# A change to a kernel

A Trainium2 kernel in Tile. Each change is traced through the code before it is run; then its result is given, and at the end why.

## The inputs

From the reference program:

~~~python
D_MODEL = 1024
BATCH = 1
SEQ = 512
DEPTH = 1
GRID_W = 64
CTX_LEN = 256
DN_HEADS = 8
DN_HEAD_DIM = 128
DN_WIDTH = DN_HEADS * DN_HEAD_DIM
SHORT_CONV = 5
CHUNK = 64
POOL_GROUPS = 4
POOL_WINDOWS = (2, 4, 8, 16)
POOL_WIDTH = D_MODEL
POOL_GROUP_DIM = POOL_WIDTH // POOL_GROUPS
D_MIX = DN_WIDTH + POOL_WIDTH
PROJ_SIZES = (3 * DN_WIDTH, 4 * DN_HEADS, DN_WIDTH, POOL_WIDTH, POOL_WIDTH)
D_PROJ = sum(PROJ_SIZES)
PROJ_SPLITS = tuple(int(s) for s in np.cumsum(PROJ_SIZES)[:-1])
EPS = 1e-6
DEPTH_2 = 2
N_HEADS = 8
HEAD_DIM = 64
ATTN_WIDTH = N_HEADS * HEAD_DIM
CONV_CH = 512
CONV_K = 31
D_FF = 2816
D_PLE = 256
Q_BLOCK = 128
FFN_RES = 0.5
Q0 = 0
K0 = Q0 + ATTN_WIDTH
V0 = K0 + ATTN_WIDTH
F0 = V0 + ATTN_WIDTH
C0 = F0 + N_HEADS
GA0 = C0 + 2 * CONV_CH
GC0 = GA0 + D_MODEL
IN_COLS = GC0 + D_MODEL
_drawn_inputs = setup_inputs
def setup_inputs(seed=0):
    out = dict(first_inputs(seed))
    for name, value in second_inputs(seed + 1).items():
        if name != "x":
            out[name + "_2"] = value
    return out
def setup_inputs(seed=0):
    import zlib
    import numpy as np
    out = dict(_drawn_inputs(seed))
    spreads = {}
    factors = {'ctx': 3.077, 'c_ctx': 3.66, 'b_mod': 4.848, 'conv_b_2': 3.861, 'g_ple_2': 5.145}
    for name, (base, spread) in spreads.items():
        noise = np.random.default_rng([zlib.crc32(name.encode()), seed]).standard_normal(out[name].shape)
        drawn = base * np.exp(spread * noise) if base else spread * noise
        out[name] = __import__('jax').numpy.asarray(drawn.astype(out[name].dtype))
    for name, factor in factors.items():
        out[name] = (out[name] * factor).astype(out[name].dtype)
    return out
~~~

## The kernel

This version passes the check below. Parts that the changes do not touch are left out, as marked.

~~~python
import numpy as np
from contextlib import ExitStack
import concourse.bass as bass
import concourse.tile as tile
from concourse import mybir
F32 = mybir.dt.float32
F32R = mybir.dt.float32r
AF = mybir.ActivationFunctionType
ALU = mybir.AluOpType
PSUM = bass.MemoryType.PSUM
P = 128
S = 512
D = 1024
KD = D // P
FF = 2816
NFF = FF // P
HALF = NFF // 2
GRP = 8
UNIT = 4
AHEAD = 3
ENG2 = dict(pe="v", dup="a", pt="vv")
BANKS2 = (4, 4)
TAPS0 = 12
TAPSV = 8
GATES0 = 1
FILL = (3, 4, 3, 0, 1, 2, 1, 2)
TAPS1 = (1, 1, 2, 1)
TAPS2 = 12
CONV_AT = 5
NEG = -float(2 ** 100)
EPS = 1e-6
# ... lines 32 to 34 left out
        def ffn(a, b):
            for half in range(2):
                for j in range(half * HALF, half * HALF + HALF):
                    for base in (0, FF):
                        o.extend((a, l, k * P, base + j * P) for k in range(KD))
                for m in range(KD):
                    o.extend((b, l, j * P, m * P) for j in range(half * HALF, half * HALF + HALF))
# ... lines 42 to 66 left out
def pack(order, arrays):
    ng = -(-len(order) // GRP)
    out = np.zeros((ng, P, GRP, P), np.float32)
    for i, (name, l, r, c) in enumerate(order):
        out[i // GRP, :, i % GRP, :] = arrays[name][l, r:r + P, c:c + P]
    return out.reshape(ng, P, GRP * P)
class Stream:
    def __init__(self, tc, pool, dram, order, whole=()):
        self.tc, self.nc, self.pool, self.dram, self.order, self.whole = tc, tc.nc, pool, dram, order, whole
        self.i = 0
        self.units = {}
        self.raw = {}
    def _load(self, u):
# ... lines 80 to 83 left out
        if g not in self.raw:
            self.raw = {g: self.pool.tile([P, GRP * P], F32, tag="wraw", name="wraw", bufs=3)}
# ... lines 86 to 91 left out
        hi = self.pool.tile([P, UNIT * P], F32R, tag="whi", name="whi", bufs=3)
        lo = self.pool.tile([P, UNIT * P], F32R, tag="wlo", name="wlo", bufs=3)
# ... lines 94 to 97 left out
    def get(self, key, n=1):
        assert self.order[self.i] == key, (self.i, self.order[self.i], key)
        u = self.i // UNIT
        assert (self.i + n - 1) // UNIT == u
        self._load(u)
        self._load(u + 1)
        self.units.pop(u - 1, None)
        hi, lo = self.units[u]
        o = (self.i % UNIT) * P
        self.i += n
        return hi[:, o:o + n * P], None if lo is None else lo[:, o:o + n * P]
    def group(self, dst):
        assert self.i % GRP == 0
        self.nc.sync.dma_start(dst, self.dram[self.i // GRP])
        self.i += GRP
class K:
    pass
def make_consts(tc, kk, cpool):
    nc = tc.nc
    kk.ident = cpool.tile([P, P], F32, name="ident")
    nc.gpsimd.memset(kk.ident, 0.0)
    nc.gpsimd.affine_select(out=kk.ident, in_=kk.ident, compare_op=ALU.not_equal, fill=1.0, base=0,
                            pattern=[[-1, P]], channel_multiplier=1)
    kk.ones = {}
    for n in (1024, 512):
        t = cpool.tile([P, P], F32, name=f"ones{n}")
        nc.vector.memset(t, 1.0 / n)
        kk.ones[n] = t
    kk.epsb = cpool.tile([P, 1], F32, name="epsb")
    nc.vector.memset(kk.epsb, EPS)
    kk.identr = cpool.tile([P, P], F32R, name="identr")
    nc.vector.tensor_copy(kk.identr, kk.ident)
def mm3(nc, ps, w, x, start, stop):
    wh, wl = w
    xh, xl = x
    nc.tensor.matmul(ps, lhsT=wh, rhs=xh, start=start, stop=False)
    nc.tensor.matmul(ps, lhsT=wh, rhs=xl, start=False, stop=False)
    nc.tensor.matmul(ps, lhsT=wl, rhs=xh, start=False, stop=stop)
def split_scaled(nc, hi, lo, src, scale):
    nc.scalar.activation(hi, src, AF.Copy, scale=scale)
    nc.vector.scalar_tensor_tensor(lo, src, scale, hi.bitcast(F32), op0=ALU.mult, op1=ALU.subtract)
def split(nc, hi, lo, src):
    nc.scalar.copy(hi, src)
    nc.vector.tensor_tensor(lo, src, hi.bitcast(F32), op=ALU.subtract)
def par_col(par, po, name, l, m, j=0):
    o = po[name][0] + (l * po[name][1] + m) * po[name][2] + j
    return par[:, o:o + 1]
def block2(tc, kk, W, h, xp, x0, sq0, p_t, par, out_t):
    nc = tc.nc
    with ExitStack() as ctx:
        cp = ctx.enter_context(tc.tile_pool(name="b2c", bufs=1))
        mp = ctx.enter_context(tc.tile_pool(name="b2m", bufs=1))
        gp = ctx.enter_context(tc.tile_pool(name="b2g", bufs=1))
        tp = ctx.enter_context(tc.tile_pool(name="b2t", bufs=1))
        sp = ctx.enter_context(tc.tile_pool(name="b2s", bufs=1))
        acc = ctx.enter_context(tc.tile_pool(name="b2a", bufs=BANKS2[0], space=PSUM))
        aux = ctx.enter_context(tc.tile_pool(name="b2u", bufs=BANKS2[1], space=PSUM))
        NB = 6
        CV = ("gh8", "gl8", "gh9", "gl9", "gh10", "gl10", "cy0", "cy1")
        po = kk.paroff
        def pcol(name, l, m, j=0):
            return par_col(par, po, name, l, m, j)
        def tmp(name="t", shape=(P, S), dt=F32):
            return tp.tile(list(shape), dt, tag="t", name=name, bufs=NB)
        def psum(name):
            return acc.tile([P, S], F32, tag="acc", name=name)
        def paux(name, shape=(P, S)):
            return aux.tile(list(shape), F32, tag="aux", name=name)
        qk2 = [[[cp.tile([66, S], F32R, name=f"{n}2{b}{i}") for n in "qk"] for i in range(2)] for b in range(2)]
# ... lines 167 to 171 left out
        maskr = cp.tile([P, P], F32R, name="maskr")
        mt = tmp("mt", (P, P))
        nc.gpsimd.memset(mt, 0.0)
        nc.gpsimd.affine_select(out=mt, in_=mt, compare_op=ALU.is_ge, fill=NEG, base=0,
                                pattern=[[-1, P]], channel_multiplier=1)
# ... lines 177 to 180 left out
        def mtile(i, name, dt=F32R):
            return mp.tile([P, S], dt, tag=f"m{i}", name=name)
        def prep(m, gname, l, alt=False):
            if alt:
                nx[0][m], nx[1][m] = mtile(2 * m, f"nh{m}"), mtile(2 * m + 1, f"nl{m}")
            else:
                nx[0][m] = xp.tile([P, S], F32R, tag=f"xh{m}", name=f"xh{m}")
                nx[1][m] = xp.tile([P, S], F32R, tag=f"xl{m}", name=f"xl{m}")
            split_scaled(nc, nx[0][m], nx[1][m], h[m], pcol(gname, l, m))
            sumsq(m)
            if m == KD - 1:
                xh[:], xl[:] = nx[0], nx[1]
        def sumsq(m):
            if m == 0:
                st.sq = tmp("sq")
                nc.scalar.activation(st.sq, h[m], AF.Square)
            else:
                t = tmp("sqm")
                nc.scalar.activation(t, h[m], AF.Square)
                nc.vector.tensor_tensor(st.sq, st.sq, t, op=ALU.add)
        def rstd(dst, ps, rows=P):
            s = tmp("rs")[:, :dst.shape[-1]]
            nc.scalar.activation(s, ps, AF.Sqrt, bias=kk.epsb)
            nc.vector.reciprocal(dst, s)
            nc.vector.scalar_tensor_tensor(s, dst, -0.5, dst, op0=ALU.mult, op1=ALU.mult)
            nc.vector.scalar_tensor_tensor(s, ps, EPS, s, op0=ALU.add, op1=ALU.mult)
            nc.vector.scalar_tensor_tensor(dst, s, 1.5, dst, op0=ALU.add, op1=ALU.mult)
        def norm(sq=None, n=1024):
            sq = st.sq if sq is None else sq
            ps = paux("ssps")
            nc.tensor.matmul(ps, lhsT=kk.ones[n], rhs=sq, start=True, stop=True)
            R = cp.tile([P, S], F32, tag="R", name="R", bufs=2)
            rstd(R, ps)
            return R
        def proj(name, l, col, ps=None, k_n=KD, x=None):
            ps = psum("pj") if ps is None else ps
            x = (xh, xl) if x is None else x
            for k in range(k_n):
                w = W.get((name, l, k * P, col))
                mm3(nc, ps, w, (x[0][k], x[1][k]), k == 0, k == k_n - 1)
            return ps
        def proj_steps(ps, name, l, col):
            for k in range(KD):
                mm3(nc, ps, W.get((name, l, k * P, col)), (xh[k], xl[k]), k == 0, k == KD - 1)
                yield
        def token_sums(sq):
            ps = paux("ts", (P, 8))
            for t in range(4):
                nc.tensor.matmul(ps[:, 2 * t:2 * t + 2], lhsT=sq[:, t * P:t * P + P], rhs=kk.ones[1024][:, 0:2],
                                 start=True, stop=True)
            return ps[:, ::2]
        def token_rstd(r, v):
            s = sp.tile([P, 4], F32, tag="ts", name="ts", bufs=2)
            nc.scalar.activation(s, v, AF.Sqrt)
            nc.vector.reciprocal(r, s)
            nc.vector.scalar_tensor_tensor(s, r, -0.5, r, op0=ALU.mult, op1=ALU.mult)
            nc.vector.tensor_tensor(s, v, s, op=ALU.mult)
            nc.vector.scalar_tensor_tensor(r, s, 1.5, r, op0=ALU.add, op1=ALU.mult)
        def spread(r):
            ps = paux("spread")
            for t in range(4):
                nc.tensor.matmul(ps[:, t * P:t * P + P], lhsT=r[:, t:t + 1].to_broadcast([P, P]), rhs=kk.ident,
                                 start=True, stop=True)
            return ps
        def first_norm():
            v = [sp.tile([P, 4], F32, name=f"fv{i}") for i in range(2)]
            r = [sp.tile([P, 4], F32, name=f"fr{i}") for i in range(2)]
# ... lines 248 to 255 left out
            R = cp.tile([P, S], F32, tag="R", name="R", bufs=2)
            nc.scalar.copy(R, spread(r[1]))
            def scale_h():
                Rh = tmp("Rh")
                nc.scalar.copy(Rh, spread(r[0]))
                for m in range(KD):
                    nc.vector.tensor_tensor(h[m], h[m], Rh, op=ALU.mult)
            return R, scale_h
        def ffn(l, wi, wo, after, first=False):
            if first:
                R, scale_h = first_norm()
            else:
                R = norm()
            for half in range(2):
                gh, gl = [], []
                for jj in range(HALF):
# ... lines 272 to 280 left out
                    g1 = gp.tile([P, S], F32R, tag=f"gh{jj}", name=f"gh{jj}")
                    g2 = gp.tile([P, S], F32R, tag=f"gl{jj}", name=f"gl{jj}")
# ... lines 283 to 295 left out
        def gt(i, hl, name):
            return gp.tile([P, S], F32R, tag=f"g{hl}{i}", name=name)
        def mixer(l, after):
            R = norm()
# ... lines 300 to 324 left out
            def dup(dst, src):
                if ENG2["dup"] == "a":
                    nc.scalar.copy(dst, src)
                elif ENG2["dup"] == "p":
                    nc.gpsimd.tensor_copy(dst, src)
                else:
                    nc.vector.tensor_copy(dst, src)
            def glu(cb):
                pa = proj("w_in_2", l, 1544 + cb * P)
                pb = proj("w_in_2", l, 1544 + 512 + cb * P)
                a = gp.tile([P, S], F32, tag=CV[cb], name="ca")
                nc.vector.tensor_tensor(a, pa, R, op=ALU.mult)
                b = tmp("cg")
                nc.vector.tensor_tensor(b, pb, R, op=ALU.mult)
                nc.scalar.activation(b, b, AF.Sigmoid)
                nc.vector.tensor_tensor(a, a, b, op=ALU.mult)
                ca.append(a)
            def conv_steps():
                for cb in range(4):
                    yy = gp.tile([P, S], F32, tag=CV[4 + cb], name="cy")
                    nc.vector.tensor_scalar(yy, ca[cb], pcol("conv_w", l, cb, 30), pcol("conv_b", l, cb),
                                            op0=ALU.mult, op1=ALU.add)
                    yield
                    for j in range(29, -1, -1):
                        s = 30 - j
                        nc.vector.scalar_tensor_tensor(yy[:, s:], ca[cb][:, :S - s], pcol("conv_w", l, cb, j),
                                                       yy[:, s:], op0=ALU.mult, op1=ALU.add)
                        yield
                    y.append(yy)
            conv = conv_steps()
            done = [0]
            def taps(n):
                while n > 0 and done[0] < 31 * len(ca):
                    next(conv)
                    done[0] += 1
                    n -= 1
                if done[0] == 124:
                    next(conv, None)
            def heads(hp, qk1, filler):
                rr = [slice(64 * i, 64 * i + 64) for i in range(2)]
                def fill(n):
                    for _ in range(n):
                        next(filler, None)
                pp = [[], []]
                for qb in range(4):
# ... lines 370 to 378 left out
                    for i, ps in enumerate(pss):
                        o = ps[:, :n]
                        nc.tensor.matmul(ps[:, qs], lhsT=kk.identr, rhs=maskr, start=False, stop=True)
                        sm = sp.tile([P, 4], F32, tag="sm", name="sm", bufs=4)
                        nc.vector.tensor_reduce(sm[:, 0:1], o, axis=mybir.AxisListType.X, op=ALU.max, negate=True)
                        pe = cp.tile([P, n], F32, tag=f"pe{qb}", name="pe", bufs=2)
                        nc.scalar.activation(pe, o, AF.Exp, bias=sm[:, 0:1], accum_out=sm[:, 1:2])
                        nc.vector.reciprocal(sm[:, 2:3], sm[:, 1:2])
                        if ENG2["pe"] == "a":
                            nc.scalar.activation(pe, pe, AF.Copy, scale=sm[:, 2:3])
                        else:
                            nc.vector.tensor_scalar(pe, pe, sm[:, 2:3], None, op0=ALU.mult)
# ... lines 391 to 393 left out
                for kb in range(4):
                    n = S - kb * P
                    pts = []
                    for i in range(2):
# ... lines 398 to 404 left out
                        pts.append(t)
                    fill(FILL[4 + kb])
                    for i, r in enumerate(rr):
                        nc.tensor.matmul(po_[r, kb * P:], lhsT=vt[kb][:, hp * P + 64 * i:hp * P + 64 * i + 64], rhs=pts[i],
# ... lines 409 to 417 left out
            Rt = sp.tile([P, 8], F32, tag="Rt", name="Rt")
            rstd(Rt, pst)
            vps = [psum(f"v{t}") for t in range(4)]
            for k in range(KD):
                wh, wl = W.get(("w_in_2", l, k * P, 1024), 4)
                for t in range(4):
                    ts = slice(t * P, t * P + P)
                    nc.tensor.matmul(vps[t], lhsT=xh[k][:, ts], rhs=wh, start=k == 0, stop=False)
                    nc.tensor.matmul(vps[t], lhsT=xl[k][:, ts], rhs=wh, start=False, stop=False)
                    nc.tensor.matmul(vps[t], lhsT=xh[k][:, ts], rhs=wl, start=False, stop=k == KD - 1)
            vt = [mtile(t, f"vt{t}", F32) for t in range(4)]
            for t in range(4):
                nc.scalar.activation(vt[t], vps[t], AF.Copy, scale=Rt[:, 2 * t:2 * t + 1])
            taps(TAPSV)
            pf = proj("f_2", l, 0)
# ... lines 433 to 437 left out
            nc.scalar.activation(e, z, AF.Abs)
            nc.scalar.activation(e, e, AF.Exp, scale=-1.0)
            nc.scalar.activation(e, e, AF.Ln, bias=1.0)
            nc.vector.scalar_tensor_tensor(e, z, 0.0, e, op0=ALU.min, op1=ALU.subtract, reverse1=True)
            c = tmp("c")[0:72]
            nc.vector.tensor_tensor_scan(c, e, e, 0.0, op0=ALU.add, op1=ALU.max)
            cs.append(cp.tile([72, S], F32R, tag="cs", name="cs"))
# ... lines 445 to 447 left out
            def gate_steps(i):
                pg = psum("pj")
                yield from proj_steps(pg, "w_in_2", l, 2568 + i * P)
                g = tmp("ga")
                nc.vector.tensor_tensor(g, pg, R, op=ALU.mult)
                nc.scalar.activation(g, g, AF.Sigmoid)
                gates.append(g)
            def gate(i):
                for _ in gate_steps(i):
                    pass
            def first_gates():
                for i in range(GATES0):
                    yield from gate_steps(i)
# ... lines 461 to 516 left out
        def ple(l, after):
            R = norm()
            pr = [gp.tile([P, S], F32, tag=f"gh{8 + k}", name="pr") for k in range(2)]
# ... lines 520 to 549 left out
        v = sp.tile([P, 4], F32, name="lv")
        r = sp.tile([P, 4], F32, name="lr")
        nc.vector.tensor_scalar(v, token_sums(st.sq), EPS, None, op0=ALU.add)
        token_rstd(r, v)
        R = spread(r)
# ... lines 555 to 559 left out
def blocks(v, n):
    v = np.asarray(v)
    return np.ascontiguousarray(v.reshape(-1, n, P).transpose(2, 0, 1).reshape(P, -1))
def par_block2(a):
    cols, off, at = [], {}, 0
    def add(name, arr, nb, nj):
        nonlocal at
        cols.append(arr)
        off[name] = (at, nb, nj)
        at += arr.shape[1]
# ... lines 570 to 580 left out
def arrays2(a):
    f = np.zeros((2, D, P), np.float32)
    f[:, :, 0:8] = f[:, :, 64:72] = np.asarray(a["w_in_2"])[:, :, 1536:1544]
    r = {k: np.asarray(a[k]) for k in ("w_ff1_in_2", "w_ff1_out_2", "w_in_2", "w_attn_out_2", "w_conv_out_2", "w_out_2",
                           "w_ff2_in_2", "w_ff2_out_2", "w_ple_gate_2", "w_ple_proj_2")}
    r["f_2"] = f
    return r
NX = 512
NCX = 256
NT = NX + NCX
AX = mybir.AxisListType.X
NH = 8
AB_AT = 4
TILED = (1, 1, 0, 0)
LOADS = 'xxxxxxxxccwwwQQKKwwwQQKKww'
PAIRS = [[2 * i, 2 * i + 1, 2 * i + 8, 2 * i + 9] for i in range(4)]
MODACT = 1
STEPS = 'kzmpvcqwf'
BANKS = (3, 2, 3)
ENG = {'uc': 'a', 'ux': 'a', 'kN': 'a', 'vN': 'a', 'B': 'a', 'new': 'a', 'y1': 'a', 'O': 'a', 'y2': 'a', 'S': 'a', 'up': 'a', 'sq': 'v', 'fs': 'v'}
TAIL = ('g4', 'm', 'z', 'c', 'i0', 'd0', 'i1', 'g0', 'o0', 'd1', 'o1', 'f', 'i2', 'd2', 'o2', 'i3', 'd3', 'o3')
POOLS = (2, 4, 8, 16)
def order1():
    o = []
    def rows(name, col, n=KD, r=0):
        o.extend((name, 0, r + k * P, col) for k in range(n))
    def z(hd):
        rows("w_in", 3104 + hd * P)
    def mod(bs):
        for k in range(KD):
            o.extend(("w_mod", 0, k * P, b * P) for b in bs)
# ... lines 612 to 622 left out
    def pool_in(g):
        for e in range(2):
            rows("w_in", 4128 + (2 * g + e) * P)
# ... lines 626 to 644 left out
def arrays1(a):
    ab = np.zeros((1, D, P), np.float32)
    w = np.asarray(a["w_in"])
    ab[:, :, 0:32] = w[:, :, 3072:3104]
    return {"w_mod": np.asarray(a["w_mod"]), "ab": ab, "w_in": w,
            "pool_w": np.asarray(a["pool_w"]).reshape(1, D, 256), "w_out": np.asarray(a["w_out"])}
def par_block1(a):
    cols, off, at = [], {}, 0
    def add(name, arr):
        nonlocal at
        cols.append(np.asarray(arr, np.float32))
        off[name] = at
        at += arr.shape[1]
# ... lines 658 to 668 left out
def pool_counts():
    out = np.zeros((4, 8, 64), np.float32)
    for g, w in enumerate(POOLS):
        def n(m):
            i = np.arange(m)
            return np.clip(i - w // 2 + w, 0, m) - np.clip(i - w // 2, 0, m)
        out[g] = 1.0 / (n(8)[:, None] * n(64)[None, :])
    return out.reshape(4, 512)
def block1(tc, kk, W, h, xp, hp, xt, ctxt, par1, po, rcnt, prep2):
    nc = tc.nc
    with ExitStack() as ctx:
        cp = ctx.enter_context(tc.tile_pool(name="b1c", bufs=1))
        tp = ctx.enter_context(tc.tile_pool(name="b1t", bufs=1))
        sp = ctx.enter_context(tc.tile_pool(name="b1o", bufs=1))
        dp = ctx.enter_context(tc.tile_pool(name="b1d", bufs=2, space=bass.MemoryType.DRAM))
        acc = ctx.enter_context(tc.tile_pool(name="b1a", bufs=BANKS[0], space=PSUM))
        mis = ctx.enter_context(tc.tile_pool(name="b1m", bufs=BANKS[1], space=PSUM))
        chn = ctx.enter_context(tc.tile_pool(name="b1s", bufs=BANKS[2], space=PSUM))
        par = sp.tile([P, par1.shape[1]], F32, name="par1")
        nc.sync.dma_start(par, par1)
        def pcol(name, i=0, n=1):
            return par[:, po[name] + i:po[name] + i + n]
        def tmp(name="t", shape=(P, S), dt=F32):
            return tp.tile(list(shape), dt, tag="t", name=name, bufs=5)
        def scaled(key, dst, src, scale=None):
            if ENG[key] == "v":
                if scale is None:
                    nc.vector.tensor_copy(dst, src)
                else:
                    nc.vector.tensor_scalar(dst, src, scale, None, op0=ALU.mult)
            elif scale is None:
                nc.scalar.copy(dst, src)
            else:
                nc.scalar.activation(dst, src, AF.Copy, scale=scale)
        def pacc(name):
            return acc.tile([P, S], F32, tag="acc", name=name)
        def pchn(name):
            return chn.tile([P, S], F32, tag="chn", name=name)
        def pmis(name):
            return mis.tile([P, S], F32, tag="mis", name=name)
        def triangle(dst, op, fill, pattern, base=0, cm=1, init=0.0):
            nc.gpsimd.memset(dst, init)
            nc.gpsimd.affine_select(out=dst, in_=dst, compare_op=op, fill=fill, base=base,
                                    pattern=pattern, channel_multiplier=cm)
        cons = {}
        for d in range(2):
            t = tmp("tri", (P, P))
            triangle(t, ALU.is_ge, 0.0, [[1, P] if d == 0 else [-1, P]], cm=-1 if d == 0 else 1, init=1.0)
            cons["tri", d] = t
            m = tmp("m", (P, P))
            triangle(m, ALU.is_ge, NEG, [[1, P] if d == 0 else [-1, P]], cm=-1 if d == 0 else 1)
            mr = cp.tile([P, P], F32R, name=f"maskr{d}")
            nc.vector.tensor_copy(mr, m)
            cons["maskr", d] = mr
        for b in (16, 32, 64):
            g = 64 // b
            mk = cp.tile([P, P], F32, name=f"mk{b}")
            mv = mk.rearrange("p (g t b) -> p g t b", t=2, b=b)
            nc.gpsimd.memset(mk, -1.0)
            for t in range(2):
                lo = b if t == 0 else 0
                nc.gpsimd.affine_select(out=mv[:, :, t], in_=mv[:, :, t], compare_op=ALU.is_ge, fill=0.0, base=-lo,
                                        pattern=[[-2 * b, g], [0, b]], channel_multiplier=1)
                nc.gpsimd.affine_select(out=mv[:, :, t], in_=mv[:, :, t], compare_op=ALU.is_ge, fill=0.0, base=lo + b - 1,
                                        pattern=[[2 * b, g], [0, b]], channel_multiplier=-1)
            cons["mk", b] = mk
        onesm = cp.tile([P, P], F32, name="onesm")
        nc.vector.memset(onesm, 1.0)
        zs = sp.tile([80, 16], F32R, name="zsel")
        zt = tmp("zt", (80, 16))
        nc.gpsimd.memset(zt, 0.0)
        for base in (0, -64):
            nc.gpsimd.affine_select(out=zt, in_=zt, compare_op=ALU.not_equal, fill=1.0, base=base,
                                    pattern=[[-1, 16]], channel_multiplier=1)
        nc.vector.tensor_copy(zs, zt)
        DD = []
        for i in range(1):
            lt = cp.tile([112, 16, 16], F32, name=f"Lt{i}")
            nc.gpsimd.memset(lt, 0.0)
            xx = cp.tile([112, 16, 16], F32, name=f"Xx{i}")
            nc.gpsimd.memset(xx, 0.0)
            nc.gpsimd.affine_select(out=xx, in_=xx, compare_op=ALU.not_equal, fill=1.0, base=0,
                                    pattern=[[1, 16], [-1, 16]], channel_multiplier=0)
            DD.append((lt, xx))
        cm = sp.tile([P, 2 * KD + 30], F32, name="cm")
        nc.vector.memset(cm, 0.0)
        for i, nme in enumerate(("c", "cc")):
            nc.scalar.activation(cm[:, i:2 * KD:2], pcol(nme, 0, 8), AF.Silu)
        sum4 = sp.tile([P, 2], F32, name="sum4")
        nc.gpsimd.memset(sum4, 0.0)
        for base in range(0, -P, -32):
            nc.gpsimd.affine_select(out=sum4, in_=sum4, compare_op=ALU.not_equal, fill=1.0, base=base,
                                    pattern=[[-1, 2]], channel_multiplier=1)
        modv = sp.tile([P, 24, 2], F32, name="modv")
        def modulation(bs, tiled, tiles):
            ps = pacc("mod")
            n = P if tiled else 2
            for k in range(KD):
                w = tiles(k)
                if tiled:
                    o = k % 4 * 32
                    nc.tensor.matmul(ps[o:o + 32], lhsT=cm[:, 2 * k:2 * k + 32], rhs=w, start=k < 4, stop=k >= 4)
                else:
                    nc.tensor.matmul(ps[0:2], lhsT=cm[:, 2 * k:2 * k + 2], rhs=w, start=k == 0, stop=k == KD - 1)
            row = tmp("mrow")[0:n]
            with tc.high_priority():
# ... lines 775 to 778 left out
                for j in (0, 2):
                    nc.vector.tensor_tensor(modv[:, bs[j]:bs[j] + 2], pm[:, 2 * j:2 * j + 4].rearrange("p (a b) -> p a b", b=2),
                                            pcol("b_mod", bs[j], 2).unsqueeze(2).to_broadcast([P, 2, 2]), op=ALU.add)
        raw = [[], []]
        mods = []
        for c in LOADS:
            if c == "x":
                m = len(raw[0])
                t = cp.tile([P, NX], F32, tag=f"o{m}", name=f"raw{m}")
                nc.sync.dma_start(t, xt[m * P:m * P + P, :])
                raw[0].append(t)
            elif c == "c":
                m = len(raw[1])
                t = cp.tile([P, 4, NCX], F32, tag="P", name=f"rawc{m}", bufs=2)
                nc.sync.dma_start(t, ctxt[m * P:m * P + 4 * P, :].rearrange("(m p) n -> p m n", p=P))
                raw[1].extend(t[:, j] for j in range(4))
            else:
                if c == "w":
                    t = W.pool.tile([P, 8 * P], F32, tag="wraw", name="mw", bufs=3)
                else:
                    t = cp.tile([P, 12 * P if c == "Q" else 8 * P], F32, tag="QK" if c == "K" else c, name="mw", bufs=2)[:, :8 * P]
                W.group(t)
                mods.append(t)
        def newton(r, v, s):
            nc.vector.scalar_tensor_tensor(s, r, -0.5, r, op0=ALU.mult, op1=ALU.mult)
            nc.vector.tensor_tensor(s, v, s, op=ALU.mult)
            nc.vector.scalar_tensor_tensor(r, s, 1.5, r, op0=ALU.add, op1=ALU.mult)
        def squares(i):
            R, n = raw[i], (NX, NCX)[i]
            sq = sp.tile([P, NT + 6], F32, tag=f"u{n // NX}", name="sq")[:, :n]
            nc.scalar.activation(sq, R[0], AF.Square)
            for m in range(1, KD):
                t = tmp("sqm")[:, :n]
                nc.scalar.activation(t, R[m], AF.Square)
                nc.vector.tensor_tensor(sq, sq, t, op=ALU.add)
            return sq
        def normalize(i, sq):
# ... lines 816 to 826 left out
            for c in range(nt):
                nc.tensor.matmul(pr[:, c * P:c * P + P], lhsT=r[:, c:c + 1].to_broadcast([P, P]), rhs=kk.ident, start=True, stop=True)
            for m in range(KD):
                nc.vector.tensor_tensor(R[m], R[m], pr, op=ALU.mult)
        A = sp.tile([P, KD, 2], F32, name="A")
        xh, xl, ch_, cl_ = [], [], [], []
        def modulated(m):
            nc.vector.tensor_scalar(A[:, m], modv[:, KD + m], 1.0, pcol("gain", m), op0=ALU.add, op1=ALU.mult)
            for i, n in ((1, NCX), (0, NX)):
                t = raw[i][m]
                if MODACT > i:
                    nc.scalar.activation(t, t, AF.Identity, scale=A[:, m, i:i + 1], bias=modv[:, m, i:i + 1])
                else:
                    nc.vector.tensor_scalar(t, t, A[:, m, i:i + 1], modv[:, m, i:i + 1], op0=ALU.mult, op1=ALU.add)
                if i == 0:
                    a = xp.tile([P, S], F32R, tag=f"xh{m}", name=f"xh{m}")
                    b = xp.tile([P, S], F32R, tag=f"xl{m}", name=f"xl{m}")
                    xh.append(a)
                    xl.append(b)
                else:
                    ab_ = hp.tile([P, S], F32R, tag=f"h{m}", name=f"cx{m}")
# ... lines 848 to 851 left out
        def first_modulation(i):
            modulation(PAIRS[i], TILED[i], lambda k: mods[4 * i + k // 2][:, k % 2 * 4 * P:(k % 2 + 1) * 4 * P])
# ... lines 854 to 862 left out
        def project(col, with_ctx, name="w_in"):
            px = pacc("px")
            pc = pacc("pc")[:, :NCX] if with_ctx else None
            for k in range(KD):
                w = W.get((name, 0, k * P, col))
                if with_ctx:
                    mm3(nc, pc, w, (ch_[k], cl_[k]), k == 0, k == KD - 1)
                mm3(nc, px, w, (xh[k], xl[k]), k == 0, k == KD - 1)
            return px, pc
        def chunk(tc_, tx_, c):
            return tc_[:, c * P:c * P + P] if c < 2 else tx_[:, c * P - NCX:c * P - NCX + P]
# ... lines 874 to 881 left out
        def gcol(name):
            return sp.tile([P, 6, 16], F32, name=name)
        z, e, g_ = (tmp(n)[:, :96].rearrange("p (c r) -> p c r", r=16) for n in ("gz", "ge", "gg"))
        beta = gcol("beta")
        ea = sp.tile([P, 16], F32, name="ea")
        nc.scalar.activation(ea, pcol("a_log", 0, 16), AF.Exp)
        nc.vector.tensor_tensor(z, ptv[:, :, 0:16], pcol("dt_bias", 0, 16).unsqueeze(1).to_broadcast([P, 6, 16]), op=ALU.add)
        nc.scalar.activation(beta, ptv[:, :, 16:32], AF.Sigmoid)
        nc.scalar.activation(e, z, AF.Abs)
        nc.scalar.activation(e, e, AF.Exp, scale=-1.0)
        nc.scalar.activation(e, e, AF.Ln, bias=1.0)
        nc.vector.scalar_tensor_tensor(e, z, 0.0, e, op0=ALU.max, op1=ALU.add)
        nc.vector.scalar_tensor_tensor(g_, e, -1.0, ea.unsqueeze(1).to_broadcast([P, 6, 16]), op0=ALU.mult, op1=ALU.mult)
        pg = pmis("G")
        for d in range(2):
            nc.tensor.matmul(pg[:, d * 48:d * 48 + 48], lhsT=cons["tri", d], rhs=g_[:, :, 8 * d:8 * d + 8], start=True, stop=True)
        nc.tensor.matmul(pg[:, 96:192], lhsT=onesm, rhs=g_, start=True, stop=True)
        G, negG, eG, negeG, etail, egl = (gcol(n) for n in ("G", "negG", "eG", "negeG", "etail", "egl"))
        for d in range(2):
            nc.vector.tensor_copy(G[:, :, 8 * d:8 * d + 8], pg[:, d * 48:d * 48 + 48].rearrange("p (c r) -> p c r", r=8))
        gl = pg[:, 96:192].rearrange("p (c r) -> p c r", r=16)
        nc.vector.tensor_scalar(negG, G, -1.0, None, op0=ALU.mult)
        nc.scalar.activation(eG, G, AF.Exp)
        nc.vector.tensor_scalar(negeG, eG, -1.0, None, op0=ALU.mult)
        nc.vector.tensor_tensor(etail, gl, G, op=ALU.subtract)
        nc.scalar.activation(etail, etail, AF.Exp)
        nc.scalar.activation(egl, gl, AF.Exp)
        G2 = tmp("G2")[:, :480].rearrange("p (c r) -> p c r", r=80)
        nc.vector.memset(G2, 0.0)
        Gr = sp.tile([P, 6, 16], F32R, name="Gr")
# ... lines 912 to 914 left out
        GT = cp.tile([80, NT], F32R, name="GT")
# ... lines 916 to 921 left out
        for i in range(4):
            u = sp.tile([P, NT + 6], F32, tag=f"u{i}", name=f"u{i}")
            for o in (0, NCX + 2, NT + 4):
                nc.gpsimd.memset(u[:, o:o + 2], 0.0)
            us[i] = u
        turn = [0]
        def conv5(px, pc, blk, dst):
# ... lines 929 to 938 left out
            t = sp.tile([P, NT + 2], F32, tag="cv", name="cv", bufs=1)[:, :n]
            w = [pcol("conv_w", blk * 5 + j) for j in range(5)]
            nc.scalar.activation(t, u[:, lo:lo + n], AF.Copy, scale=w[2])
            for j in (0, 1, 3, 4):
                nc.vector.scalar_tensor_tensor(t, u[:, lo + j - 2:lo + j - 2 + n], w[j], t, op0=ALU.mult, op1=ALU.add)
# ... lines 944 to 948 left out
        def tok(c):
            o = c * P + (2 if c >= 2 else 0)
            return slice(o, o + P)
        def k_in(hd):
# ... lines 953 to 956 left out
            st.kN = cp.tile([P, 6, P], F32, tag="kN", name="kN", bufs=2)
# ... lines 958 to 962 left out
            ss = sp.tile([P, 4, 6], F32, tag="ssk", name="ssk", bufs=2)
# ... lines 964 to 977 left out
            st.ga = sp.tile([P, 2, 6, 2], F32, tag="ga", name="ga", bufs=2)
            rec = ss[:, 2].unsqueeze(2).to_broadcast([P, 6, 2])
            nc.vector.tensor_tensor(st.ga[:, 0], beta[:, :, hd::8], rec, op=ALU.mult)
            nc.vector.tensor_tensor(st.ga[:, 1], st.ga[:, 0], etail[:, :, hd::8], op=ALU.mult)
            st.rn = ss[:, 1]
            return st
        def v_in(st):
            hd = st.hd
            px, pc = project(2048 + hd * P, True)
            vT = conv5(px, pc, 16 + hd, None)
            st.v = cp.tile([P, 6, P], F32, tag="vN", name="vN", bufs=2)
            for a, b in ((0, 2), (2, 6)):
                pt = pmis("vNp")
                for c in range(a, b):
                    nc.tensor.transpose(pt[:, (c - a) * P:(c - a) * P + P], vT[:, tok(c)], kk.ident)
                for c in range(a, b):
                    scaled("vN", st.v[:, c], pt[:, (c - a) * P:(c - a) * P + P], st.rn[:, c:c + 1])
        def q_in(st):
            hd = st.hd
            px, _ = project(hd * P, False)
            st.qT = cp.tile([P, NX], F32, tag="qT", name="qT", bufs=2)
            conv5(px, None, hd, st.qT)
            qs = tmp("qsq")
            nc.scalar.activation(qs, st.qT, AF.Square)
            pq = pmis("ssq")
            for c in range(4):
                nc.tensor.matmul(pq[:, 2 * c:2 * c + 2], lhsT=qs[:, c * P:c * P + P], rhs=onesm[:, 0:2], start=True, stop=True)
            st.sq = sp.tile([P, 4], F32, tag="ssq", name="ssq", bufs=2)
            nc.vector.tensor_scalar(st.sq, pq[:, 0:8:2], EPS, P * EPS, op0=ALU.add, op1=ALU.mult)
        def pre(st):
# ... lines 1008 to 1010 left out
            for d in range(2):
                r = 8 * d + hd
                e = cp.tile([P, 6, P], F32, tag="E", name="E", bufs=2)
                E.append(e)
                for a, b in ((0, 2), (2, 6)):
                    n = (b - a) * P
                    ps = pmis("Ep")
                    nc.tensor.matmul(ps[:, :n], lhsT=zs[:, r:r + 1].to_broadcast([80, P]), rhs=GT[:, a * P:b * P],
                                     start=True, stop=False)
                    nc.tensor.matmul(ps[:, :n].rearrange("p (c r) -> p c r", r=P), lhsT=kk.identr,
                                     rhs=cons["maskr", d].unsqueeze(1).to_broadcast([P, b - a, P]), start=False, stop=True)
                    for c in range(a, b):
                        nc.scalar.activation(e[:, c], ps[:, (c - a) * P:(c - a) * P + P], AF.Exp, bias=negG[:, c, r:r + 1])
            st.B = cp.tile([P, 6, P], F32, tag="B", name="B", bufs=2)
            for c in range(6):
                scaled("B", st.B[:, c], E[1][:, c], st.ga[:, 0, c, 1:2])
            for c in range(6):
# ... lines 1028 to 1033 left out
            db = dp.tile([6, 8, 16, 16], F32, tag="db", name="db")
# ... lines 1035 to 1042 left out
            T = tmp("T")[0:112, :256].rearrange("p (r c) -> p r c", c=16)
            for i in range(1, 16):
                nc.vector.tensor_tensor(T[:, :i, :i], lt[:, i, :i].unsqueeze(2).to_broadcast([112, i, i]), X[:, :i, :i], op=ALU.mult)
                nc.vector.tensor_reduce(X[:, i, :i], T[:, :i, :i].rearrange("p j c -> p c j"), axis=AX, op=ALU.add, negate=True)
            XT = tmp("XT")[0:112, :256].rearrange("p (r c) -> p r c", c=16)
            nc.vector.tensor_copy(XT, X.rearrange("p r c -> p c r"))
            st.P = cp.tile([P, 6, 2, P], F32, tag="P", name="Pm", bufs=2)
            st.Q = cp.tile([P, 6, 2, P], F32, tag="Q", name="Qm", bufs=2)
            for dst, f, w in ((st.P, (1, XT), (0, X)), (st.Q, (0, X), (1, XT))):
                dq = dp.tile([6, 2, 8, 16, 16], F32, tag="dq", name="dq")
                for p0, (t, y) in ((0, f), (64, w)):
                    nc.sync.dma_start(dq[:, t].rearrange("m b r c -> m b (r c)"), y[p0:p0 + 48].rearrange("p r c -> p (r c)"))
                nc.gpsimd.memset(dst, 0.0)
                fl = dst.rearrange("p c t r -> p (c t) r")
                for b in range(8):
                    s = slice(16 * b, 16 * b + 16)
                    nc.sync.dma_start(fl[s, :, s], dq[:, :, b].rearrange("m t r c -> r (m t) c"))
        def weights(st):
            st.QK = cp.tile([P, 2, 4, P], F32, tag="QK", name="QK", bufs=2)
            ps = pmis("QKp")
            for c in range(4):
                nc.tensor.matmul(ps[:, c * P:c * P + P], lhsT=st.kT[:, tok(2 + c)], rhs=st.qT[:, c * P:c * P + P], start=True, stop=True)
            for d in range(2):
                nc.vector.tensor_tensor(st.QK[:, d], st.E[d][:, 2:6], ps.rearrange("p (c r) -> p c r", r=P), op=ALU.mult)
        def merge(st):
            for b in (16, 32, 64):
                g = 64 // b
                def alt(t, c):
                    base = t[:, c, 0, 0:b]
                    return bass.AP(tensor=base.tensor, offset=base.offset, ap=[base.ap[0], [2 * b, g], [P + b, 2], [1, b]])
                for m0 in (0, 3):
                    Xt = tp.tile([P, 3, P], F32, tag="Xt", name="Xt", bufs=2)
# ... lines 1075 to 1078 left out
                    nc.vector.tensor_tensor(Xt, pX[:, :384].rearrange("p (m r) -> p m r", r=P),
                                            cons["mk", b].unsqueeze(1).to_broadcast([P, 3, P]), op=ALU.mult)
                    for m in range(3):
                        o = slice(m * P, m * P + P)
                        nc.tensor.matmul(pP[:, o], lhsT=Xt[:, m], rhs=alt(st.P, m0 + m), start=True, stop=True)
                    if b < 64:
                        new = tp.tile([P, 3, P], F32, tag="new", name="new", bufs=2)
# ... lines 1086 to 1097 left out
        def chains(st):
            hd = st.hd
            kc = [st.kT[:, tok(c)] for c in range(6)]
            O = cp.tile([P, 4, P], F32, tag="O", name="O", bufs=1)
            st.O = O
            SS = [cp.tile([P, P], F32, tag=f"S{d}", name="S", bufs=1) for d in range(2)]
            order = ((0, 1, 2, 3, 4, 5), (1, 0, 5, 4, 3, 2))
            seen = set()
            for i in range(6):
                for d in range(2):
# ... lines 1108 to 1114 left out
                    if i > 0:
# ... lines 1116 to 1120 left out
                        rhs = tp.tile([P, P], F32, tag="rhs", name="rhs", bufs=2)
                        nc.vector.scalar_tensor_tensor(rhs, pa, negeG[:, c, r:r + 1], st.v[:, c], op0=ALU.mult, op1=ALU.add)
                    else:
                        rhs = st.v[:, c]
                    nc.tensor.matmul(py, lhsT=st.P[:, c, 1 - d], rhs=rhs, start=True, stop=True)
                    if i < 5:
                        y2 = tp.tile([P, P], F32, tag="y2", name="y2", bufs=2)
# ... lines 1128 to 1131 left out
                        else:
                            nc.vector.scalar_tensor_tensor(Sd, Sd, egl[:, c, r:r + 1], pa, op0=ALU.mult, op1=ALU.add)
                    if isx:
                        y1 = tp.tile([P, P], F32, tag="y1", name="y1", bufs=2)
                        scaled("y1", y1, py, st.ga[:, 0, c, d:d + 1])
                        if c in seen:
                            nc.vector.scalar_tensor_tensor(O[:, x], pb, eG[:, c, r:r + 1], O[:, x], op0=ALU.mult, op1=ALU.add)
                        else:
                            scaled("O", O[:, x], pb, eG[:, c, r:r + 1])
                            seen.add(c)
                        nc.tensor.matmul(po_, lhsT=st.QK[:, d, x], rhs=y1, start=True, stop=True)
                        nc.vector.tensor_tensor(O[:, x], O[:, x], po_, op=ALU.add)
        oT = []
        def finish(st, z):
            f = sp.tile([P, 4, 4], F32, tag="f", name="f", bufs=2)
# ... lines 1147 to 1159 left out
        def zproj(hd):
            px, _ = project(3104 + hd * P, False)
            t = cp.tile([P, S], F32, tag=f"o{hd}", name="zd")
            nc.scalar.activation(t, px, AF.Silu)
            return t
# ... lines 1165 to 1187 left out
        for m in range(KD):
            t = hp.tile([P, S], F32, tag=f"h{m}", name=f"h{m}")
            nc.sync.dma_start(t, xt[m * P:m * P + P, :])
            h.append(t)
        ups = [sp.tile([P, NT + 6], F32, tag=f"u{2 + e}", name="up")[:, :640].rearrange("p (r c) -> p r c", c=80) for e in range(2)]
        cns = [cp.tile([P, 6, P], F32, tag="E", name="cn", bufs=2).rearrange("p c r -> p (c r)")[:, :640].rearrange("p (r c) -> p r c", c=80)
               for _ in range(2)]
        qt = cp.tile([P, 1536], F32, tag="Q", name="rows", bufs=2)
        rows = qt[:, :1024].rearrange("p (r c) -> p r c", c=64)
        rns = [sp.tile([P, 14, 64], F32, tag="cv", name="rn0", bufs=1),
               cp.tile([P, 14, 64], F32, tag="B", name="rn1", bufs=2)]
        yl2 = cp.tile([P, 2, S], F32R, tag="QK", name="yl2", bufs=2)
        dt = cp.tile([P, 3, S], F32R, tag="P", name="dsp", bufs=2)
        dsp = ((dt[:, 0], dt[:, 1]), (dt[:, 2], yl2[:, 0]))
        yt = cp.tile([P, 3, S], F32R, tag="Q", name="ysp", bufs=2)
        yp = ((yt[:, 0], yt[:, 1]), (yt[:, 2], yl2[:, 1]))
        boxes = [t.rearrange("p (r c) -> p r c", c=64) for t in (qt[:, 1024:], cp.tile([P, S], F32, tag="qT", name="box", bufs=2))]
        zps = [cp.tile([P, 6, P], F32, tag=t, name="zp", bufs=2).rearrange("p c r -> p (c r)")[:, :S] for t in ("kN", "vN")]
        for t in ups:
            nc.gpsimd.memset(t, 0.0)
        nc.gpsimd.memset(rows, 0.0)
        def pool_in(g):
            w = POOLS[g]
            rc = tmp("rcn")
            nc.sync.dma_start(rc, rcnt[g:g + 1, :].to_broadcast([P, S]))
            for e in range(2):
                px, _ = project(4128 + (2 * g + e) * P, False)
                up = ups[e]
                scaled("up", up[:, :, 8:72], px.rearrange("p (r c) -> p r c", c=64))
# ... lines 1217 to 1227 left out
                if w == 16:
# ... lines 1229 to 1231 left out
                    nc.vector.tensor_tensor(v4[:, 6:7], v4[:, 4:5], v4[:, 5:6], op=ALU.add)
                    summed = v4[:, 6:7].to_broadcast([P, 8, 64])
                else:
                    cur, off, lo, hi_, k = rows, 4, -(w // 2), 8 + w // 2 - 1, 1
# ... lines 1236 to 1250 left out
        def pool_mid(g):
            for e in range(2):
                px, _ = project(5152 + (2 * g + e) * P, False)
                nc.scalar.activation(zps[e], px, AF.Silu)
            for e in range(2):
                zp = zps[e]
                py = pacc("py")
                for c in range(2):
                    mm3(nc, py, W.get(("pool_w", 0, g * 256 + c * P, e * P)), dsp[c], c == 0, c == 1)
                nc.vector.scalar_tensor_tensor(zp, py, pcol("pool_scale", 2 * g + e), zp, op0=ALU.mult, op1=ALU.mult)
                split(nc, *yp[e], zp)
        def pool_out(g):
            for m in range(KD):
                ps = pacc("wo")
                for k in range(2):
                    mm3(nc, ps, W.get(("w_out", 0, 1024 + (2 * g + k) * P, m * P)), yp[k], k == 0, k == 1)
                nc.vector.scalar_tensor_tensor(h[m], ps, modv[:, 16 + m, 0:1], h[m], op0=ALU.mult, op1=ALU.add)
# ... lines 1268 to 1287 left out
        for tag, n, nb in (("P", 3, 2), ("P", 3, 2), ("Q", 3, 2), ("QK", 2, 2), ("QK", 2, 2), ("E", 1, 2), ("E", 1, 2), ("B", 1, 2)):
            t = cp.tile([P, n, S], F32R, tag=tag, name="os", bufs=nb)
# ... lines 1290 to 1295 left out
        sq1 = kk.sqp.tile([P, S], F32, tag="sq1", name="sq1")
        sq2 = kk.sqp.tile([P, S], F32, tag="sq2", name="sq2")
        for m in range(KD):
# ... lines 1299 to 1302 left out
            for dst, sc in ((sq1, 1.0), (sq2, pcol("final_gain", m))):
                t = dst if m == 0 else tmp("sqo")
                nc.scalar.activation(t, h[m], AF.Square, scale=sc)
                if m:
                    nc.vector.tensor_tensor(dst, dst, t, op=ALU.add)
# ... lines 1308 to 1310 left out
def tile_main(tc, xt, ctxt, w1, w2, p1, p2, rcnt, pt, out_t, off1, off2):
    nc = tc.nc
    with ExitStack() as ctx:
        cp = ctx.enter_context(tc.tile_pool(name="cp", bufs=1))
        wp = ctx.enter_context(tc.tile_pool(name="wp", bufs=1))
        hp = ctx.enter_context(tc.tile_pool(name="hp", bufs=1))
        xp = ctx.enter_context(tc.tile_pool(name="xp", bufs=1))
        kk = K()
        kk.sqp = cp
        kk.paroff = off2
        make_consts(tc, kk, cp)
        par = cp.tile([P, p2.shape[1]], F32, name="par2")
# ... lines 1323 to 1327 left out
        def prep(m):
            a = xp.tile([P, S], F32R, tag=f"xh{m}", name=f"xh{m}")
            b = xp.tile([P, S], F32R, tag=f"xl{m}", name=f"xl{m}")
            split_scaled(nc, a, b, h[m], par_col(par, off2, "g_ff1", 0, m))
            x0[0].append(a)
            x0[1].append(b)
# ... lines 1334 to 1351 left out
def kernel(**inputs):
    import concourse.bacc as _bacc
    from concourse.bass_utils import run_bass_kernel_spmd as _run
    arrays, off1, off2 = host_arrays(inputs)
    nc = _bacc.Bacc("TRN2", target_bir_lowering=False, num_devices=1)
    args, feed = [], {}
    for name, a in arrays.items():
        feed[f"in_{name}_dram"] = a
        args.append(nc.dram_tensor(f"in_{name}_dram", a.shape, mybir.dt.from_np(a.dtype), kind="ExternalInput").ap())
    args.append(nc.dram_tensor("out_0_dram", (D, S), F32, kind="ExternalOutput").ap())
# ... lines 1362 to 1367 left out
~~~

## The check

Each version is built for the chip and then run in the instruction-level simulator with its race detector on. The run must end, and the outputs must be finite and agree with the reference within bounds. A version can fail by a data race, a semaphore race, a deadlock, NaN or inf, wrong values, a read of memory that it has not written, or a refusal by the build. The simulator fills memory that was never written with NaN and refuses most reads of bytes that still belong to an earlier tile. Tile gives a tile its slot at its first write; tiles of one tag take their slots in the order in which the code first writes them, while other ready work may be reordered; a deadlock over slots is found when the kernel is built.

## Change 1, to the kernel above

~~~diff
--- before.py
+++ after.py
@@ -715,11 +715,6 @@
             t = tmp("tri", (P, P))
             triangle(t, ALU.is_ge, 0.0, [[1, P] if d == 0 else [-1, P]], cm=-1 if d == 0 else 1, init=1.0)
             cons["tri", d] = t
-            m = tmp("m", (P, P))
-            triangle(m, ALU.is_ge, NEG, [[1, P] if d == 0 else [-1, P]], cm=-1 if d == 0 else 1)
-            mr = cp.tile([P, P], F32R, name=f"maskr{d}")
-            nc.vector.tensor_copy(mr, m)
-            cons["maskr", d] = mr
         for b in (16, 32, 64):
             g = 64 // b
             mk = cp.tile([P, P], F32, name=f"mk{b}")
@@ -1016,11 +1011,11 @@
                     n = (b - a) * P
                     ps = pmis("Ep")
                     nc.tensor.matmul(ps[:, :n], lhsT=zs[:, r:r + 1].to_broadcast([80, P]), rhs=GT[:, a * P:b * P],
-                                     start=True, stop=False)
-                    nc.tensor.matmul(ps[:, :n].rearrange("p (c r) -> p c r", r=P), lhsT=kk.identr,
-                                     rhs=cons["maskr", d].unsqueeze(1).to_broadcast([P, b - a, P]), start=False, stop=True)
+                                     start=True, stop=True)
                     for c in range(a, b):
                         nc.scalar.activation(e[:, c], ps[:, (c - a) * P:(c - a) * P + P], AF.Exp, bias=negG[:, c, r:r + 1])
+                nc.gpsimd.affine_select(out=e, in_=e, compare_op=ALU.is_ge, fill=0.0, base=0,
+                                        pattern=[[0, 6], [1 - 2 * d, P]], channel_multiplier=2 * d - 1)
             st.B = cp.tile([P, 6, P], F32, tag="B", name="B", bufs=2)
             for c in range(6):
                 scaled("B", st.B[:, c], E[1][:, c], st.ga[:, 0, c, 1:2])
~~~

### Trace

1. The hunks.
   - Hunk 1 drops, for each `d`, the temporary `m` (pool `b1t`, tag `t`, 5 slots), the F32R tile `maskr{d}` (512 bytes per partition each) and the key `cons["maskr", d]`.
   - Hunk 2 makes the `zs` × `GT` matmul in `pre` the only one of its group (`stop=True`) and drops the `kk.identr` mask matmul into the same `Ep` bank.
   - Hunk 2 also adds a GpSimd `affine_select`, in place on `e` ([128, 6, 128], tag `E`, 2 slots), after both runs of Exp.

2. Is the removed key still read? The printed readers were only the deleted matmul lines. `heads` reads its own `maskr`, made in `block2`. `kk.identr` is still written in `make_consts` and read there. Parts of `pre`, `merge` and `chains` are left out, so they are not judged.

3. Does tag `t` still work with one fewer write per direction? The two `tri` tiles stay live until the `pg` matmuls, leaving three of five slots. `gz`, `ge` and `gg` fill those three. Removing `m` adds no holder, and `maskr{d}` only frees space. No cycle of slots is added.

4. PSUM group. For `(a, b) = (0, 2)`, n = 256; for `(2, 6)`, n = 512, exactly 2 KiB. The remaining matmul has `start=True`, so it clears the bits and overwrites every column that Exp reads. Nothing depends on the dropped matmul for initialization.

5. Is the new predicate the old one? For d = 0 the old pattern was `[[1, P]]` with cm = -1: keep where r - p >= 0. The new one is `[[0, 6], [1, P]]` with cm = -1, the same for all six chunks. For d = 1 both give p - r >= 0. At p = 127, r = 0, d = 0 the value is -127, filled with 0; at p = r it is 0, kept. The triangles agree.

6. Is the operand legal? `e` is an F32 SBUF tile, and GpSimd touches no PSUM here. The pattern has two free dims matching 6 × 128; a zero step already appears in the `mk` construction. The output covers its input exactly.

7. Order. Six Exp instructions on ScalarE write `e[:, 0]` to `e[:, 5]`: c = 0, 1 in the first run and 2 to 5 in the second. The select reads and rewrites all six, and `scaled("B", st.B[:, c], E[1][:, c], ...)` reads afterwards. These are tracked accesses to one tile, so semaphores are generated for ScalarE to GpSimd and back. Each core's partitions are its own, so no cross-core read arises. No race follows.

8. What does Exp now receive? Formerly masked elements got about -2^100 and Exp gave 0. Now the argument is G[r] - G[p] everywhere. `g_` is -(softplus) × `ea`, never positive, and `tri` for d = 0 sums p <= r. With r = 0 and p = 127 the argument is the sum of 127 positive decays. For d = 1 the opposite corner gives the same size.

9. Can it overflow fp32? Exp exceeds the fp32 range above about 88.7, so an average decay of 0.70 per token over 127 tokens is enough. `z` near 0 gives softplus 0.69; with `ea` = 1 that is 88, right at the limit. Any head with `ea` of a few, or with positive `z`, passes it. The factor 4.848 on `b_mod` enlarges shifts and gains of the normalized tokens and so can widen `z`. `a_log` and `dt_bias` have no printed distribution, so the exact maximum cannot be formed.

10. Does the later fill rescue it? The select replaces the element rather than multiplying, so an inf becomes 0 and need not reach `st.B` or `st.QK`. Where no overflow occurs, the kept triangle is unchanged and the result is correct. However, the ScalarE output itself would hold inf before the fill, which is a non-finite value on the way. The Trainium skill's ScalarE activation LUT page gives exp no saturation to a safe finite value: +Inf maps to +Inf, and the function overflows far positive.

11. Weighing. Layout, predicate, bank use, slots and ordering close. The open fault is the unmasked exponential over a 128-token chunk: decays of ordinary size take it beyond range before the mask acts. It depends on undisclosed input values, so a pass remains quite possible. The forecast is an inf in `e` written by Exp, met before the select.

Verdict before the run: it produces NaN or inf (chance of passing: 42 in 100).

### Result

The version produced NaN or inf.

~~~text
NonfiniteError: dt.float32@Ep_708_set:[[512, 128], [1, 128]]_acted has 4536 nonfinite elements, 27.685546875%
~~~

## Trying a fix

Steps 8 to 10 found it. `Ep_708` is a PSUM tile of tag `mis`; the view is one 128 × 128 chunk, and 4536 of its 16384 results, 27.685546875%, left the unmasked Exp nonfinite. The discarded triangle can be filled before Exp, as the mask matmul did.

~~~diff
--- before.py
+++ after.py
@@ -1014,7 +1014,8 @@
                                      start=True, stop=True)
                     for c in range(a, b):
-                        nc.scalar.activation(e[:, c], ps[:, (c - a) * P:(c - a) * P + P], AF.Exp, bias=negG[:, c, r:r + 1])
-                nc.gpsimd.affine_select(out=e, in_=e, compare_op=ALU.is_ge, fill=0.0, base=0,
+                        nc.scalar.activation(e[:, c], ps[:, (c - a) * P:(c - a) * P + P], AF.Identity, bias=negG[:, c, r:r + 1])
+                nc.gpsimd.affine_select(out=e, in_=e, compare_op=ALU.is_ge, fill=NEG, base=0,
                                         pattern=[[0, 6], [1 - 2 * d, P]], channel_multiplier=2 * d - 1)
+                nc.scalar.activation(e, e, AF.Exp)
             st.B = cp.tile([P, 6, P], F32, tag="B", name="B", bufs=2)
             for c in range(6):
~~~

`Identity` stores only finite differences in `e`; the select puts `NEG` in the discarded triangle, and Exp turns it into 0. Kept arguments are sums of nonpositive decays, so their Exp stays at or below about 1. No tile, slot or bank is added, only one in-place Exp per direction, ordered by tracked accesses. What remains is a fault the overflow hid, such as the three-dimensional select pattern or a left-out reader; that weighs little. Chance of passing: 91 in 100.

The patched version passed the check.

The run confirms that `fill=NEG` before Exp closes the fault in the simulator; the patched version was not run on a chip. It cures the fault: Exp no longer receives the positive sums. The mask stays on GpSimd, with neither `maskr{d}` nor its matmul. Given up are `fill=0.0` after Exp and the chunk-wise Exp, since the Exp over all six chunks now waits for the select. The forecast's possible hidden fault did not show.

## Why change 1 failed

The deciding rule is the check's: an activation output must be finite, even where a later instruction replaces it. Before the change, the `kk.identr` matmul added `NEG` to the discarded triangle while it was still in PSUM, so the same Exp saw a hugely negative argument there and gave 0.

On a chip (not run) the unpatched select would likely put 0 over each inf before the printed readers `st.B` and `st.QK`, so probably only the checker objects.

The trace in hindsight. The forecast was right. Steps 8 and 9 decided it: 127 decays averaging 0.70 sum to 88.9, past 88.7, and softplus at 0 gives 127 x 0.693, about 88.0, as stated. Step 9's "Any head with `ea` of a few, or with positive `z`, passes it" holds only when the other factor stays near or above its example (`z` near 0, or `ea` = 1), because each decay is the product of `ea` and the softplus: a small `ea` with a positive `z` can stay in range. Step 2's "read there" for `kk.identr` is wrong: `make_consts` only writes it; the remaining printed reader is in `heads`. The triangle tests in step 5 hold for both directions. Step 9 left the size open because the distributions of `a_log` and `dt_bias` are not printed; the result settles that the range is passed. Step 10 rightly placed the inf at the ScalarE output, before the fill. Step 2 set aside left-out lines; the patched version also lacks the removed mask, uses the same triangle pattern with another fill, and passed.

To carry over. When a causal mask moves from before an Exp to after it, bound the exponent on the discarded triangle using the chunk length and decay sizes, since a later fill does not stop the Exp itself from overflowing.
